# A change to a kernel

A Trainium2 kernel in raw Bass. Each change is traced through the code before it is run; then its result is given, and at the end why.

## The inputs

From the reference program:

~~~python
D_MODEL = 1024
BATCH = 1
SEQ = 512
DEPTH = 2
DEC_BATCH = 8
DEC_SEQ = 8
PAST_LEN = 4096
PAGE_SIZE = 128
N_MIXERS = 2
N_HEADS = 4
DK = D_MODEL // 8
DV = D_MODEL // 4
QK_W = N_HEADS * DK
V_W = N_HEADS * DV
CONV_W = 4
GATE_RANK = 16
GLA_NORMALIZER = 16.0
D_FF = ((8 * D_MODEL // 3 + 255) // 256) * 256
MLSTM_CHUNK = 64
GLA_CHUNK = 32
N_MLSTM = (DEPTH + 1) // 2
N_GLA = DEPTH // 2
EPS = 1e-6
kernel_name = 'hybrid_mlstm_gla_macaron_step'
_drawn_inputs = setup_inputs
def setup_inputs(seed: int = 0) -> dict:
    key = jax.random.key(seed)
    ks = jax.random.split(key, 24)
    nrm = lambda k, shape, s: jax.random.normal(k, shape, jnp.float32) * s
    mlstm_in_w = 2 * QK_W + 2 * V_W + 2 * N_HEADS
    gla_in_w = 2 * QK_W + 2 * V_W + GATE_RANK
    f_bias = jnp.linspace(3.0, 6.0, N_HEADS, dtype=jnp.float32)[None, :] + nrm(ks[15], (N_MLSTM, N_HEADS), 0.01)
    return {
        'x_prompt': nrm(ks[0], (BATCH, SEQ, D_MODEL), 1.0),
        'x_sample': nrm(ks[1], (DEC_BATCH, DEC_SEQ, D_MODEL), 1.0),
        'state_mlstm_C': nrm(ks[2], (N_MLSTM, DEC_BATCH, N_HEADS, DK, DV), 0.5),
        'state_mlstm_n': nrm(ks[3], (N_MLSTM, DEC_BATCH, N_HEADS, DK), 0.5),
        'state_mlstm_m': nrm(ks[4], (N_MLSTM, DEC_BATCH, N_HEADS), 0.5),
        'state_mlstm_conv': nrm(ks[5], (N_MLSTM, DEC_BATCH, CONV_W - 1, 2 * QK_W), 1.0),
        'state_gla_S': nrm(ks[6], (N_GLA, DEC_BATCH, N_HEADS, DK, DV), 0.5),
        'norm_w': 1.0 + nrm(ks[7], (DEPTH, 3, D_MODEL), 0.02),
        'final_norm_w': 1.0 + nrm(ks[8], (D_MODEL,), 0.02),
        'ffn_w_gate': nrm(ks[9], (DEPTH, 2, D_MODEL, D_FF), D_MODEL ** -0.5),
        'ffn_w_up': nrm(ks[10], (DEPTH, 2, D_MODEL, D_FF), D_MODEL ** -0.5),
        'ffn_w_down': nrm(ks[11], (DEPTH, 2, D_FF, D_MODEL), D_FF ** -0.5),
        'mlstm_w_in': nrm(ks[12], (N_MLSTM, D_MODEL, mlstm_in_w), D_MODEL ** -0.5),
        'mlstm_conv_w': nrm(ks[13], (N_MLSTM, CONV_W, 2 * QK_W), CONV_W ** -0.5),
        'mlstm_conv_b': nrm(ks[14], (N_MLSTM, 2 * QK_W), 0.01),
        'mlstm_b_i': nrm(ks[16], (N_MLSTM, N_HEADS), 0.1),
        'mlstm_b_f': f_bias,
        'mlstm_hnorm_w': 1.0 + nrm(ks[17], (N_MLSTM, V_W), 0.02),
        'mlstm_w_out': nrm(ks[18], (N_MLSTM, V_W, D_MODEL), V_W ** -0.5),
        'gla_w_in': nrm(ks[19], (N_GLA, D_MODEL, gla_in_w), D_MODEL ** -0.5),
        'gla_w_a2': nrm(ks[20], (N_GLA, GATE_RANK, QK_W), GATE_RANK ** -0.5),
        'gla_b_a': nrm(ks[21], (N_GLA, QK_W), 0.01),
        'gla_hnorm_w': 1.0 + nrm(ks[22], (N_GLA, V_W), 0.02),
        'gla_w_out': nrm(ks[23], (N_GLA, V_W, D_MODEL), V_W ** -0.5),
    }
def setup_inputs(seed=0):
    import zlib
    import numpy as np
    out = dict(_drawn_inputs(seed))
    spreads = {}
    factors = {'final_norm_w': 2.995, 'mlstm_hnorm_w': 3.27, 'gla_b_a': 8.0, 'gla_hnorm_w': 6.328}
    for name, (base, spread) in spreads.items():
        noise = np.random.default_rng([zlib.crc32(name.encode()), seed]).standard_normal(out[name].shape)
        drawn = base * np.exp(spread * noise) if base else spread * noise
        out[name] = __import__('jax').numpy.asarray(drawn.astype(out[name].dtype))
    for name, factor in factors.items():
        out[name] = (out[name] * factor).astype(out[name].dtype)
    return out
~~~

## The kernel

This version passes the check below. Parts that the changes do not touch are left out, as marked.

~~~python
import concourse.bass as bass
from concourse import mybir
from contextlib import ExitStack
import numpy as np
D_MODEL = 1024
SEQ, DEC_BATCH, DEC_SEQ = 512, 8, 8
N_HEADS, DK, DV = 4, 128, 256
CONV_W = 4
GATE_RANK = 16
GLA_NORMALIZER = 16.0
D_FF = 2816
EPS = 1e-6
P = 128
SAMPLE = DEC_BATCH * DEC_SEQ
TOK = SAMPLE + SEQ
HALF_TOK = TOK // 2
# ... lines 17 to 20 left out
TILE_AT = [0] + [SAMPLE + P * c for c in range(N_CH)]
# ... lines 22 to 30 left out
def schedule():
    out, pair, hidden, seven = [], 0, 0, 0
    for layer in range(2):
        for part in ("a", "mixer", "b"):
            norm = 3 * layer + ("a", "mixer", "b").index(part)
            if part == "mixer":
                for kind, pairs in (("QK", 4), ("MIX", 8), ("OUT", 4)):
                    out.append(dict(kind=kind, pairs=pairs, base=pair, mixer=layer, norm=norm, k=KT_X))
                    pair += pairs
                continue
# ... lines 41 to 49 stand in the diff
    return out, pair
PHASES, N_PAIRS = schedule()
def constants():
    s, t = np.arange(P)[:, None], np.arange(P)[None, :]
    ident = np.eye(P, dtype=np.float32)
    ones = np.ones((P, P), np.float32)
    causal = np.where(s <= t, 0.0, NEG).astype(np.float32)
    same = (s // DEC_SEQ == t // DEC_SEQ) & (s <= t)
    causal_s = np.where(same, 0.0, NEG).astype(np.float32)[:, :SAMPLE]
# ... lines 59 to 74 left out
GATES = F_AT + N_HEADS
G_LOW = KT_X * GATES
# ... lines 77 to 88 left out
def program(nc, io):
# ... lines 90 to 92 left out
    with ctx:
        def sb(name, shape, dt=f32):
            return ctx.enter_context(nc.sbuf_tensor(name, shape, dt))
        def sem(name):
            return ctx.enter_context(nc.semaphore(name))
# ... lines 98 to 107 left out
        th_hi = inner.enter_context(nc.sbuf_tensor("th_hi", [P, 4, 4, HALF_TOK], f32r))
        inner.close()
        v_tok = sb("v_tok", [P, TT, N_HEADS * DV])
        scratch = sb("scratch", [P, 10, TOK])
# ... lines 112 to 139 left out
        th_lo = inner.enter_context(nc.sbuf_tensor("th_lo", [P, 4, 4, HALF_TOK], f32r))
# ... lines 141 to 156 left out
        def T(i):
            return scratch[:, i, :]
        def T2(i):
            return scratch[:, i:i + 2, :]
# ... lines 161 to 179 left out
        def conv_out_at(m):
            at = (m % 3) * (N_HEADS * TOK // 3)
            return og[:, N_HEADS:KT_X, :].rearrange("p a n -> p (a n)")[:, at:at + CONV_OUT]
# ... lines 183 to 190 left out
        def late_weights(tensor, pp, blk, n):
            at = (2 * (pp - 2) + blk) * n
            return tensor[:, :, :].rearrange("p k n -> p (k n)")[:, at:at + n]
        def unit(buf, half, u):
            return buf[:, 2 * half + u // 2, u % 2 * UNIT:(u % 2 + 1) * UNIT]
        def raw_tiles(half, blk, odd):
            return raw[:, 2 * half + blk, :].rearrange("p (k o n) -> p k o n", o=2, n=P)[:, :, odd, :]
# ... lines 198 to 202 left out
        FIRST, SECOND = slice(0, HALF_TOK), slice(HALF_TOK, TOK)
        P1_COPY, U2_COPY, U4_COPY = T(3)[:, FIRST], T(3)[:, SECOND], T(4)[:, FIRST]
# ... lines 205 to 207 left out
        norm_in, const_in, state_in, state_out, out_done = (sem(n) for n in (
            "norm_in", "const_in", "state_in", "state_out", "out_done"))
# ... lines 210 to 215 left out
        even_ready, u_sum, u_hi_done, u_lo_done, gate_ready, up_ready = (sem(n) for n in (
            "even_ready", "u_sum", "u_hi_done", "u_lo_done", "gate_ready", "up_ready"))
# ... lines 218 to 242 left out
        final_ready, dve_chain, act_chain = sem("final_ready"), sem("dve_chain"), sem("act_chain")
# ... lines 244 to 247 left out
        def _(sp):
            def block_source(ph, i, s):
                if ph["kind"] == "G":
                    w = io["w_gate"] if s % 2 == 0 else io["w_up"]
                    m = ph["ffn"] * (D_FF // P) + ph["k0"] + 2 * i + s // 2
                    return w[bass.ds(m, 1), :, :]
                if ph["kind"] == "D":
                    m = ph["ffn"] * KT_X + 4 * i + s
# ... lines 256 to 280 left out
            def mlstm_loads(base):
# ... lines 282 to 284 left out
                for row, src in enumerate((T(6), T(7), T(3))):
# ... lines 286 to 350 left out
            for j, ph in enumerate(PHASES):
# ... lines 352 to 366 left out
        def _(pe):
            def split_product(out, w_pair, x_pair, first, last):
                (wh, wl), (xh, xl) = w_pair, x_pair
                for j, (a, b) in enumerate(((wh, xh), (wh, xl), (wl, xh))):
                    for o, c in out:
                        ins = nc.tensor.matmul(o, a, b[:, c] if c is not None else b,
                                               start=first and j == 0, stop=last and j == 2)
                return ins
            def src_waits(ph):
                if ph["kind"] == "D":
                    return [(0, hl_ready, ph["hidden"] - 1), (ph["k"] - 1, hl_ready, ph["hidden"])]
# ... lines 378 to 406 left out
            def seven_pair(ph, i, half):
                m = 2 * i + half
                pair, w, b = ph["base"] + m, ph["seven"] + m, 4 * half
                even, odd = (lambda buf, k: buf[:, 2 * k, :]), (lambda buf, k: buf[:, 2 * k + 1, :])
                def product(u, bank, right, first):
                    for k in range(KT_X // 2):
                        ws = slice(k * P, (k + 1) * P)
                        wh, wl = unit(w_hi, half, u)[:, ws], unit(w_lo, half, u)[:, ws]
                        xh, xl = right(k)
                        for j, (left, b_) in enumerate(((wh, xh), (wh, xl), (wl, xh))):
                            ins = nc.tensor.matmul(ps[:, bank, FIRST], left, b_, start=first and k == 0 and j == 0,
                                                   stop=k == KT_X // 2 - 1 and j == 2, skip_group_check=True)
                    return ins
                def x_tiles(pick, c):
                    return lambda k: (half_of(pick(xn_hi, k), c), half_of(pick(xn_lo, k), c))
                def t_tiles(t):
                    return lambda k: (th_hi[:, t, k, :], th_lo[:, t, k, :])
                if ph["group"]:
                    pe.wait_ge(t_lo_done, 8 * (ph["ffn"] + 1))
                else:
                    pe.wait_ge(u_lo_done, 4 * (ph["ffn"] + 1))
                pe.wait_ge(unit_lo, 5 * w + 1)
                product(0, b + 1, x_tiles(even, 0), True).then_inc(product_done, 1)
                pe.wait_ge(lo_done, 2 * pair + 1)
                product(1, b, x_tiles(odd, 0), True).then_inc(product_done, 1)
                pe.wait_ge(unit_lo, 5 * w + 2)
                pe.wait_ge(copy_done, 3 * w + 1)
                product(2, b + 1, t_tiles(1), False).then_inc(product_done, 1)
                pe.wait_ge(unit_lo, 5 * w + 3)
                product(3, b + 2, t_tiles(2), True).then_inc(product_done, 1)
                pe.wait_ge(unit_lo, 5 * w + 4)
                pe.wait_ge(copy_done, 3 * w + 2)
                product(0, b + 1, t_tiles(0), False).then_inc(product_done, 1)
                pe.wait_ge(lo_done, 2 * pair + 2)
                product(1, b + 3, t_tiles(3), True).then_inc(product_done, 1)
                pe.wait_ge(unit_lo, 5 * w + 5)
                pe.wait_ge(copy_done, 3 * w + 3)
                return product(2, b + 1, x_tiles(odd, 1), False)
# ... lines 445 to 452 left out
            def phase(ph):
                consumer = ph["kind"] == "G" and ph["group"] == 0
                def iteration(i, first_norm=False, bank_wait=True, by_bank=(), seven=()):
                    for half in range(2):
                        pair = ph["base"] + 2 * i + half
                        if bank_wait:
                            pe.wait_ge(psum_free, pair - 1)
                        ins = seven_pair(ph, i, half) if half in seven else feature_pair(ph, i, half, half in by_bank)
                        if first_norm and half == 0:
                            ins = token_sums(ph["norm"])
                        ins.then_inc(pe_done, 1)
# ... lines 464 to 470 stand in the diff
                        iteration(i, seven=(0, 1) if ph["kind"] == "G" else ())
            def pairwise(bank, bank_s, left, right):
                for c in range(N_CH):
                    ts = slice(SAMPLE + c * P, SAMPLE + (c + 1) * P)
                    ins = nc.tensor.matmul(ps[:, bank, c * P:(c + 1) * P], left[:, ts], right[:, ts],
                                           start=True, stop=True)
                if bank_s is not None:
                    ins = nc.tensor.matmul(ps[:, bank_s, 0:P], left[:, 0:P], right[:, 0:P], start=True, stop=True)
# ... lines 479 to 499 left out
            def sample_pieces(mixer, h, bank):
                def at(i, n):
# ... lines 502 to 505 left out
                return at
            def early_gates(mixer, base):
                pe.wait_ge(psum_free, base)
                pe.wait_ge(gate_lo_done, 1)
                for k in range(KT_X):
                    at = k * GATES if mixer == 0 else G_LOW + k * GATE_RANK
                    gs = slice(at, at + P)
# ... lines 513 to 516 left out
            def mix_qk(ph):
                base, mixer = ph["base"], ph["mixer"]
                def decay_logits(h, bank):
                    for j, (a, b) in enumerate(PIECES):
# ... lines 521 to 550 left out
            def rstd_columns(ph):
# ... lines 552 to 554 left out
                for tt, at in enumerate(TILE_AT):
                    ins = nc.tensor.matmul(ps[:, 3, tt:tt + 1], rstd[0:1, at:at + P], ones[0:1, 0:1],
                                           start=True, stop=True)
                ins.then_inc(rt_done, 1)
            def o_part(ph, h, blk, kh, piece=None):
# ... lines 560 to 570 left out
                for k in range(4 * kh, 4 * kh + 4):
# ... lines 572 to 574 left out
                    if piece is not None:
                        piece(k % 4, 4)
            def v_tile(ph, h, tt, piece=None):
# ... lines 578 to 587 left out
                out, at = ps[:, tt // 2, (tt % 2) * 256:(tt % 2) * 256 + 256], TILE_AT[tt]
                for k in range(KT_X):
                    ws = slice(k * P, (k + 1) * P)
                    xs = slice(at, at + P)
                    for j, (a, b) in enumerate(((xn_hi, w_hi), (xn_lo, w_hi), (xn_hi, w_lo))):
# ... lines 593 to 599 left out
                    if piece is not None:
# ... lines 601 to 635 left out
            def mlstm_mix(ph):
                base = ph["base"]
                def gate_columns():
                    pe.wait_ge(rexp_done, 1)
                    pe.wait_ge(psum_free, base)
                    for tt, at in enumerate(TILE_AT):
                        n = P if tt else SAMPLE
                        for j, r in enumerate((4, 5)):
                            ins = nc.tensor.matmul(ps[0:n, 7, 8 * tt + 4 * j:8 * tt + 4 * j + 4],
                                                   T(r)[0:N_HEADS, at:at + n], ident[0:N_HEADS, 0:N_HEADS],
# ... lines 646 to 738 left out
            def first_out(ph, sums, tails):
# ... lines 740 to 745 left out
                sums()
# ... lines 747 to 752 left out
            def gla_mix(ph):
# ... lines 754 to 833 left out
                for h in range(2):
                    at = 1 if h == 0 else 2
                    o_part(ph, h + 1, 0, 0)
                    updates_of(h), level(h + 2, at)
                    o_part(ph, h + 1, 0, 1)
                    level(h + 2, at + 1)
                    o_part(ph, h + 1, 1, 0, sample_part(h, 4))
                    level(h + 2, at + 2)
                    o_part(ph, h + 1, 1, 1)
                    sample_updates_of(h, 0, 4), level(h + 2, at + 3)
                    v_tile(ph, h + 1, 0)
                    sample_updates_of(h, 1, 4), level(h + 2, at + 4)
                    v_tile(ph, h + 1, 1)
                    prompt_out(h), level(h + 2, at + 5)
# ... lines 848 to 887 left out
            def last_down(ph):
                base, n = ph["base"], ph["k"] * P
                def sums(c):
# ... lines 891 to 909 left out
                pe.wait_ge(hl_ready, ph["hidden"] - 1)
                piece(0, early)
                piece(1, early)
                pe.wait_ge(hl_ready, ph["hidden"])
                piece(0, last).then_inc(pe_done, 1)
                piece(1, last).then_inc(pe_done, 1)
                for j in range(2, 8):
                    pe.wait_ge(psum_free, base + j - 2)
                    piece(j, range(ph["k"])).then_inc(pe_done, 1)
                    if j == 4:
                        sums(0)
                sums(1)
# ... lines 922 to 934 left out
        def _(act):
            chain = [0]
            def own(ins):
                chain[0] += 1
                ins.then_inc(act_chain, 1)
                act.wait_ge(act_chain, chain[0])
            def split(ph, i, half, first=False):
# ... lines 942 to 944 left out
                for blk in range(2):
                    slot = 2 * half + blk
                    act.wait_ge(raw_full[slot], 8 * (pair - half) + 16)
                    nc.scalar.activation(w_hi[:, slot, :], raw[:, slot, :], ACT.Copy).then_inc(hi_done, 1)
            def split_next(j, i, half):
                ph = PHASES[j]
                if half == 0:
                    split(ph, i, 1, first=j == 0 and i is 0)
                elif isinstance(i, int) and 2 * i + 2 == ph["pairs"]:
                    if j + 1 < len(PHASES):
                        split(PHASES[j + 1], 0, 0)
                else:
                    split(ph, i + 1, 0)
            def unit_high(half, u, src):
                return nc.scalar.activation(by_tile(unit(w_hi, half, u)), src, ACT.Copy)
            def weights_high(ph, i, half):
                pair = ph["base"] + 2 * i + half
                act.wait_ge(pe_done, pair - 1)
                act.wait_ge(raw_full[2 * half], 8 * (pair - half) + 16)
                unit_high(half, 0, raw_tiles(half, 0, 0)).then_inc(unit_hi, 1)
                unit_high(half, 1, raw_tiles(half, 0, 1)).then_inc(hi_done, 1)
            def sums_high(ph, i, half):
                w = ph["seven"] + 2 * i + half
                act.wait_ge(sum_ready, 4 * w + 3)
                unit_high(half, 2, by_tile(S2)).then_inc(unit_hi, 1)
                unit_high(half, 3, by_tile(S3)).then_inc(unit_hi, 1)
            def product_copy(dst, half):
                return nc.scalar.activation(dst, ps[:, 4 * half + 1, FIRST], ACT.Copy).then_inc(copy_done, 1)
            def seven_start(ph, i, half):
                w = ph["seven"] + 2 * i + half
                act.wait_ge(product_done, 6 * w + 1)
                product_copy(P1_COPY, half)
                unit_high(half, 0, by_tile(S1)).then_inc(unit_hi, 1)
            def seven_rest(j, ph, i, half, last):
                pair, w = ph["base"] + 2 * i + half, ph["seven"] + 2 * i + half
# ... lines 980 to 985 left out
                if not last:
                    weights_high(ph, *step(i, half))
# ... lines 988 to 991 left out
                else:
                    sums_high(ph, *step(i, half))
            def seven_rows(ph, i, half, last):
                m = 2 * i + half
                w, pair, q = ph["seven"] + m, ph["base"] + m, ph["hidden"] + m
                if ph["group"]:
                    act.wait_ge(part_ready, 4 * w + 1)
                    nc.scalar.activation(T(0)[:, FIRST], T(0)[:, FIRST], ACT.Silu)
                    act.wait_ge(pe_done, pair + 1)
                    nc.scalar.activation(T(0)[:, SECOND], ps[:, 4 * half + 1, FIRST], ACT.Silu).then_inc(gate_done, 1)
                else:
                    act.wait_ge(gate_ready, ph["scaled"] + m + 1)
                    nc.scalar.activation(T(0), T(0), ACT.Silu).then_inc(gate_done, 1)
                if not last:
                    seven_start(ph, *step(i, half))
                act.wait_ge(psum_free, pair + 1)
                nc.scalar.activation(h_hi[:, bass.ds(m, 1), :].rearrange("p o t -> p (o t)"), T(2), ACT.Copy)\
                    .then_inc(hh_done, 1)
            def t_high(ph, pp):
                n = 8 * ph["ffn"] + 2 * pp
                act.wait_ge(t_ready, n + 1)
                nc.scalar.activation(xn_hi[:, 2 * pp:2 * pp + 2, :], T2(3), ACT.Copy).then_inc(t_hi_done, 1)
                act.wait_ge(t_ready, n + 2)
                nc.scalar.activation(th_hi[:, :, pp, :], T2(5).rearrange("p a (c n) -> p (a c) n", c=2), ACT.Copy)\
                    .then_inc(t_hi_done, 1)
            def xn_high(norm, m):
                nc.scalar.activation(xn_hi[:, m, :], x[:, m, :], ACT.Copy, scale=norm_w[:, norm, m:m + 1])\
                    .then_inc(xn_hi_done, 1)
            def squares(norm, pp):
                if pp >= 2:
                    act.wait_ge(ssq_done, 4 * norm + pp - 1)
                nc.scalar.activation(T2(5) if pp == 0 else T2(3), x[:, 2 * pp:2 * pp + 2, :], ACT.Square)\
# ... lines 1024 to 1027 left out
            def evac_g(ph, i, half, between=None):
                m = 2 * i + half
                q = ph["plain"] + m
                act.wait_ge(tg_ready, q + 1)
                nc.scalar.activation(T(0), T(0), ACT.Silu).then_inc(silu_done, 1)
                if between:
                    between()
                act.wait_ge(h_ready, q + 1)
                nc.scalar.activation(h_hi[:, bass.ds(m, 1), :].rearrange("p o t -> p (o t)"), T(2), ACT.Copy)\
                    .then_inc(hh_done, 1)
            def u_even(ph, pp):
                act.wait_ge(ssq_done, 4 * ph["norm"] + 3)
                if pp >= 2:
                    act.wait_ge(u_sum, 4 * ph["ffn"] + pp - 1)
                nc.scalar.activation(T(3 + pp % 2), x[:, 2 * pp, :], ACT.Copy,
# ... lines 1043 to 1049 stand in the diff
                def seven_half(i, half, last=False):
                    seven_rest(j, ph, i, half, last)
                    seven_rows(ph, i, half, last)
                if ph["group"]:
                    seven_start(ph, 0, 0)
                    with act.Fori(0, n - 1) as i:
                        seven_half(i, 0)
                        seven_half(i, 1)
                else:
                    split_next(j, 0, 0)
                    u_even(ph, 0)
                    u_even(ph, 1)
                    u_high(ph, 0)
# ... lines 1063 to 1081 stand in the diff
            def d_phase(j, ph):
                for pp in range(4):
                    if pp == 3 and not ph["last"]:
                        weights_high(PHASES[j + 1], 0, 0)
                        sums_high(PHASES[j + 1], 0, 0)
                    else:
                        split_next(j, pp // 2, pp % 2)
                    if ph["group"] == 0:
                        for n in ((0, 1), (2,), (3,), ())[pp]:
# ... lines 1091 to 1098 left out
            def gates_copy(mixer):
                act.wait_ge(gates_done, mixer + 1)
                n, dst = (GATES, T(8)) if mixer == 0 else (GATE_RANK, T(2))
                nc.scalar.activation(two(dst[0:n, :]), ps[0:n, 4:6, 0:HALF_TOK], ACT.Copy).then_inc(gates_copied, 1)
            def mlstm_conv(base):
                def first_tap(m):
# ... lines 1105 to 1114 left out
                    nc.scalar.activation(conv_out[:, w, 0, :], buf[:, CONV_OUT:CONV_ALL], ACT.Copy)
                    nc.scalar.activation(conv_out[:, w, 1:, :], conv_seq(buf)[:, :, DEC_SEQ:CONV_S], ACT.Copy)\
# ... lines 1117 to 1123 left out
            def mlstm_qk(j, ph):
# ... lines 1125 to 1133 left out
                own(nc.scalar.activation(T(5)[R], T(5)[R], ACT.Exp))
# ... lines 1135 to 1153 left out
            def take_stage(mixer, h, bank):
                u = N_HEADS * mixer + h
                act.wait_ge(stage_done, u + 1)
                nc.scalar.activation(staged(mixer), ps[:, bank, :].rearrange("p (i n) -> p i n", n=DV), ACT.Copy)\
                    .then_inc(stage_taken, 1)
            def sample_squares(mixer, h, bank):
                act.wait_ge(ht_s_ready, N_HEADS * mixer + h + 1)
                nc.scalar.activation(T2(5)[:, :, 0:SAMPLE], two(ps[:, bank, 0:2 * SAMPLE]), ACT.Square)\
                    .then_inc(hsq_s_done, 1)
            def prompt_squares(mixer, h):
                act.wait_ge(ht_ready, N_HEADS * mixer + h + 1)
                nc.scalar.activation(T2(5)[:, :, SAMPLE:TOK], ps[:, 4:6, :], ACT.Square).then_inc(hsq_done, 1)
            def high_values(mixer, h):
# ... lines 1167 to 1171 left out
                for r in (0, SAMPLE):
                    nc.scalar.activation(vs_hi[r:r + SAMPLE, :], v_tok[0:SAMPLE, 0, h * DV:(h + 1) * DV], ACT.Copy)\
                        .then_inc(vs_hi_done, 1)
            def root(mixer, h):
                act.wait_ge(hvar_ready, N_HEADS * mixer + h + 1)
                own(nc.scalar.activation(T(9), T(9), ACT.Ln))
                nc.scalar.activation(T(9), T(9), ACT.Exp, scale=-0.5).then_inc(hr_ready, 1)
            def high(mixer, h):
                act.wait_ge(y_ready, N_HEADS * mixer + h + 1)
                nc.scalar.activation(y_hi_of(h), T2(7), ACT.Copy).then_inc(y_hi, 1)
# ... lines 1182 to 1244 left out
            def decay_parts(heads):
                for h in heads:
# ... lines 1247 to 1250 left out
                    for j, (a, b) in enumerate(PIECES):
# ... lines 1252 to 1258 left out
                own(ins)
# ... lines 1260 to 1265 left out
            def gla_qk(j, ph):
                for pp in range(4):
                    split_next(j, pp // 2, pp % 2)
# ... lines 1269 to 1313 left out
            def mix_out(j, ph):
                norm = ph["norm"] + 1
                for pp in range(4):
                    if pp:
                        split_next(j, pp // 2, pp % 2)
# ... lines 1319 to 1322 left out
            def last_down(j, ph):
                base, n = ph["base"], ph["k"] * P
                def late_split(pp):
                    act.wait_ge(pe_done, base)
                    for blk in range(2):
                        slot = 2 * (pp % 2) + blk
                        act.wait_ge(raw_full[slot], 8 * (base + 2) + 16)
                        nc.scalar.activation(late_weights(xn_hi, pp, blk, n), raw[:, slot, 0:n], ACT.Copy)\
                            .then_inc(hi_done, 1)
                def half_squares(i):
# ... lines 1333 to 1336 left out
                    nc.scalar.activation(half_of(T2(5) if pp == 0 else T2(3), c), half_of(x[:, 2 * pp:2 * pp + 2, :], c),
# ... lines 1338 to 1352 left out
            nc.scalar.activation(rstd[SAMPLE:P, 0:1], vs_lo[SAMPLE:P, 0:1].bitcast(f32), ACT.Copy)
# ... lines 1354 to 1364 left out
            nc.scalar.activation(gate_hi[:, :], gate_raw, ACT.Copy).then_inc(gate_hi_done, 1)
            act_phases = {"G": g_phase, "D": d_phase, "OUT": mix_out}
            act_mixers = {"QK": (mlstm_qk, gla_qk), "MIX": (mlstm_mix, gla_mix)}
            for j, ph in enumerate(PHASES):
# ... lines 1369 to 1375 left out
        def _(pool):
            G = nc.gpsimd
            G.memset(vs_lo[SAMPLE:P, :].bitcast(f32), 0.0).then_inc(zero_done, 1)
            for u in range(2 * N_HEADS):
# ... lines 1380 to 1385 left out
                G.tensor_tensor(vs_lo[0:SAMPLE, :], v_tok[0:SAMPLE, 0, hs], vs_hi[0:SAMPLE, :].bitcast(f32), ALU.subtract)\
# ... lines 1387 to 1390 left out
                G.tensor_tensor(k_hl[SAMPLE:P, :], k_tok_s[:, :], k_hl[0:SAMPLE, :].bitcast(f32), ALU.subtract)\
# ... lines 1392 to 1402 left out
        def _(dve):
            V = nc.vector
            chain = [0]
            def own(ins):
                chain[0] += 1
                ins.then_inc(dve_chain, 1)
                dve.wait_ge(dve_chain, chain[0])
            def split(ph, i, half, blocks=range(2)):
                pair = ph["base"] + 2 * i + half
                for blk in blocks:
                    slot = 2 * half + blk
                    dve.wait_ge(hi_done, 2 * pair + blk + 1)
                    V.tensor_tensor(w_lo[:, slot, :], raw[:, slot, :], w_hi[:, slot, :].bitcast(f32),
                                    ALU.subtract).then_inc(lo_done, 1)
            def split_next(j, i, half):
                ph = PHASES[j]
                if half == 0:
                    split(ph, i, 1)
                elif isinstance(i, int) and 2 * i + 2 == ph["pairs"]:
                    if j + 1 < len(PHASES):
                        split(PHASES[j + 1], 0, 0)
                else:
                    split(ph, i + 1, 0)
            def unit_low(half, u, src):
                return V.tensor_tensor(by_tile(unit(w_lo, half, u)), src, by_tile(unit(w_hi, half, u)).bitcast(f32),
                                       ALU.subtract)
            def sum_3(ph, i, half):
# ... lines 1430 to 1432 left out
                V.tensor_tensor(by_tile(S3), raw_tiles(half, 0, 0), raw_tiles(half, 1, 0), ALU.subtract)\
                    .then_inc(sum_ready, 1)
            def sum_1(ph, i, half):
                w = ph["seven"] + 2 * i + half
# ... lines 1437 to 1440 left out
            def sum_2(ph, i, half):
                dve.wait_ge(sum_ready, 4 * (ph["seven"] + 2 * i + half) + 2)
                V.tensor_tensor(by_tile(S2), by_tile(S1), raw_tiles(half, 0, 0), ALU.subtract).then_inc(sum_ready, 1)
            def sum_4(ph, i, half):
                m = 2 * i + half
                dve.wait_ge(sum_ready, 4 * (ph["seven"] + m) + 3)
                V.tensor_tensor(by_tile(S4), raw_tiles(half, 0, 1), by_tile(S2), ALU.subtract).then_inc(sum_ready, 1)
                dve.wait_ge(hi_done, 2 * (ph["base"] + m) + 1)
                unit_low(half, 1, raw_tiles(half, 0, 1)).then_inc(lo_done, 1)
            def sums_low(ph, i, half):
                w = ph["seven"] + 2 * i + half
# ... lines 1452 to 1455 left out
            def part(dst, half, bank, copy):
                return V.tensor_tensor(dst, ps[:, 4 * half + bank, FIRST], copy, ALU.add).then_inc(part_ready, 1)
            def rows_scale(ph, i, half):
                m = 2 * i + half
                dve.wait_ge(part_ready, 4 * (ph["seven"] + m) + 4)
                V.tensor_tensor(T(0)[:, FIRST], T(0)[:, FIRST], rstd[:, FIRST], ALU.mult)
                dve.wait_ge(pe_done, ph["base"] + m + 1)
                V.tensor_tensor(T(0)[:, SECOND], ps[:, 4 * half + 1, FIRST], rstd[:, SECOND], ALU.mult)\
                    .then_inc(gate_ready, 1)
                V.tensor_tensor(T(1), T(1), rstd[:, :], ALU.mult).then_inc(up_ready, 1)
            def rows_product(ph, i, half):
                m = 2 * i + half
                w = ph["seven"] + m
                dve.wait_ge(gate_done, w + 1)
                if ph["group"]:
                    dve.wait_ge(part_ready, 4 * w + 4)
                else:
                    dve.wait_ge(up_ready, ph["scaled"] + m + 1)
                V.tensor_tensor(T(2), T(0), T(1), ALU.mult).then_inc(psum_free, 1)
            def rows_low(ph, i, half):
                m = 2 * i + half
                dve.wait_ge(psum_free, ph["base"] + m + 1)
                dve.wait_ge(hh_done, ph["hidden"] + m + 1)
                hh = h_hi[:, bass.ds(m, 1), :].rearrange("p o t -> p (o t)").bitcast(f32)
                V.tensor_tensor(h_lo[:, bass.ds(m, 1), :].rearrange("p o t -> p (o t)"), T(2), hh, ALU.subtract)\
                    .then_inc(hl_ready, 1)
            def seven_pair(j, ph, i, half, before, last):
                pair, w = ph["base"] + 2 * i + half, ph["seven"] + 2 * i + half
                after = step(i, half)
                if before and ph["group"] == 0:
                    rows_scale(ph, *before)
                if not last:
                    dve.wait_ge(unit_lo, 5 * w + 3)
                    sum_3(ph, *after)
                if before:
                    rows_product(ph, *before)
                dve.wait_ge(sum_ready, 4 * w + 4)
                dve.wait_ge(unit_hi, 5 * w + 4)
                unit_low(half, 0, by_tile(S1)).then_inc(unit_lo, 1)
                if before:
                    rows_low(ph, *before)
                dve.wait_ge(hi_done, 2 * pair + 2)
                unit_low(half, 1, raw_tiles(half, 1, 1)).then_inc(lo_done, 1)
                dve.wait_ge(copy_done, 3 * w + 1)
                dve.wait_ge(product_done, 6 * w + 2)
                part(T(0)[:, FIRST], half, 0, P1_COPY)
                dve.wait_ge(unit_hi, 5 * w + 5)
                unit_low(half, 2, by_tile(S4)).then_inc(unit_lo, 1)
                if not last:
                    dve.wait_ge(unit_lo, 5 * w + 4)
                    sum_1(ph, *after)
                    sum_2(ph, *after)
                dve.wait_ge(copy_done, 3 * w + 2)
                dve.wait_ge(product_done, 6 * w + 4)
                part(T(4)[:, SECOND], half, 2, U2_COPY)
                if not last:
                    dve.wait_ge(unit_lo, 5 * w + 5)
                    sum_4(ph, *after)
                dve.wait_ge(copy_done, 3 * w + 3)
                part(T(1)[:, SECOND], half, 2, U4_COPY)
                if last:
                    split(PHASES[j + 1], 0, 0, (0,))
                else:
                    sums_low(ph, *after)
                dve.wait_ge(product_done, 6 * w + 6)
                dve.wait_ge(part_ready, 4 * w + 2)
# ... lines 1522 to 1542 stand in the diff
                dve.wait_ge(u_sum, n + 1)
# ... lines 1544 to 1550 stand in the diff
                n = 8 * ph["ffn"] + 2 * pp
                xs = slice(2 * pp, 2 * pp + 2)
                even, odd = T(3), T(4)
                if pp:
                    dve.wait_ge(t_lo_done, n)
                own(V.tensor_tensor(T2(3), xn_hi[:, xs, :].bitcast(f32), xn_lo[:, xs, :].bitcast(f32), ALU.add))
                V.tensor_tensor(T2(3), T2(3), bcast_mid(rstd[:, :], 2), ALU.mult).then_inc(t_ready, 1)
                dve.wait_ge(t_ready, n + 1)
                own(V.tensor_tensor(T(5)[:, FIRST], even[:, SECOND], even[:, FIRST], ALU.subtract))
                V.tensor_tensor(T(6)[:, FIRST], odd[:, SECOND], even[:, SECOND], ALU.subtract)
                own(V.tensor_tensor(T(5)[:, SECOND], odd[:, SECOND], T(5)[:, FIRST], ALU.subtract))
                V.tensor_tensor(T(6)[:, SECOND], odd[:, FIRST], T(5)[:, SECOND], ALU.subtract).then_inc(t_ready, 1)
                dve.wait_ge(t_hi_done, n + 1)
                V.tensor_tensor(xn_lo[:, xs, :], T2(3), xn_hi[:, xs, :].bitcast(f32), ALU.subtract)\
# ... lines 1565 to 1567 left out
                V.tensor_tensor(th_lo[:, :, pp, :], T2(5).rearrange("p a (c n) -> p (a c) n", c=2),
                                th_hi[:, :, pp, :].bitcast(f32), ALU.subtract).then_inc(t_lo_done, 1)
            def xn_low(norm, m):
                dve.wait_ge(xn_hi_done, KT_X * norm + m + 1)
                V.scalar_tensor_tensor(xn_lo[:, m, :], x[:, m, :], norm_w[:, norm, m:m + 1],
                                       xn_hi[:, m, :].bitcast(f32), ALU.mult, ALU.subtract).then_inc(xn_ready, 1)
            def add_squares(norm, pp):
                dve.wait_ge(sq_done, 4 * norm + pp + 1)
                if pp:
                    if pp > 1:
                        dve.wait_ge(ssq_done, 4 * norm + pp - 1)
                    V.tensor_tensor(T2(5), T2(5), T2(3), ALU.add).then_inc(ssq_done, 1)
# ... lines 1580 to 1582 left out
            def norm_variance():
                own(V.tensor_scalar(T(7).rearrange("p (j n) -> p j n", j=3), ps[:, 0:3, HALF_TOK:HALF_TOK + 192],
# ... lines 1585 to 1589 left out
            def evac_g(ph, i, half):
                m = 2 * i + half
                q = ph["plain"] + m
                pair = ph["base"] + m
                b = 4 * half
                V.tensor_tensor(cut2(T(0)), ps[:, b:b + 2, 0:HALF_TOK], cut2(rstd[:, :]), ALU.mult)\
                    .then_inc(tg_ready, 1)
                V.tensor_tensor(cut2(T(1)), ps[:, b + 2:b + 4, 0:HALF_TOK], cut2(rstd[:, :]), ALU.mult)\
                    .then_inc(psum_free, 1)
                dve.wait_ge(psum_free, pair + 1)
                dve.wait_ge(silu_done, q + 1)
                V.tensor_tensor(T(2), T(0), T(1), ALU.mult).then_inc(h_ready, 1)
                dve.wait_ge(hh_done, ph["hidden"] + m + 1)
                hh = h_hi[:, bass.ds(m, 1), :].rearrange("p o t -> p (o t)").bitcast(f32)
                V.tensor_tensor(h_lo[:, bass.ds(m, 1), :].rearrange("p o t -> p (o t)"), T(2), hh, ALU.subtract)\
                    .then_inc(hl_ready, 1)
            def g_phase(j, ph):
                n = ph["pairs"] // 2
                if ph["group"]:
                    seven_pair(j, ph, 0, 0, None, False)
                    seven_pair(j, ph, 0, 1, (0, 0), False)
                    with dve.Fori(1, n - 1) as i:
# ... lines 1612 to 1631 stand in the diff
                    rows_scale(ph, n - 1, 1)
                rows_product(ph, n - 1, 1)
                rows_low(ph, n - 1, 1)
            def add_to_x(ph, pp, scale, final):
                dve.wait_ge(pe_done, ph["base"] + pp + 1)
                b = 4 * (pp % 2)
                xs = x[:, 2 * pp:2 * pp + 2, :].rearrange("p m (c n) -> p (m c) n", c=2)
                ins = V.scalar_tensor_tensor(xs, ps[:, b:b + 4, 0:HALF_TOK], scale, xs, ALU.mult, ALU.add)
# ... lines 1640 to 1642 left out
            def d_phase(j, ph):
                for pp in range(4):
# ... lines 1645 to 1651 left out
                    else:
                        split_next(j, pp // 2, pp % 2)
                    if ph["group"] == 0:
# ... lines 1655 to 1665 left out
            def log_sigmoid_out(out, z, t):
                return V.scalar_tensor_tensor(out, z, 0.0, t, ALU.min, ALU.subtract)
            def row_logits():
# ... lines 1669 to 1672 left out
                own(V.tensor_tensor(z, raw_f, rstd[F_AT:F_AT + N_HEADS, :], ALU.mult))
                V.tensor_scalar(ig, ig, gate_bias[:, 0:1], None, ALU.add)
                own(V.tensor_scalar(z, z, gate_bias[:, 1:2], None, ALU.add))
                log_sigmoid_in(z, t).then_inc(rz_ready, 1)
            def row_sums():
# ... lines 1678 to 1680 left out
                own(log_sigmoid_out(z, z, t))
                b, g = t, z
                own(V.tensor_tensor_scan(b, reset[R], z, 0.0, ALU.mult, ALU.add))
                own(V.tensor_tensor(g, ig, b, ALU.subtract))
                own(V.tensor_copy(d0[:, 0:SAMPLE], g[:, 0:SAMPLE]))
                own(V.tensor_tensor(samples(d0)[:, :, 0], samples(g)[:, :, 0], m_in[:, :], ALU.max))
                own(V.memset(d0[:, SAMPLE:], 0.0))
                own(V.tensor_copy(chunks(d0)[:, 1:, 0], chunks(b)[:, 0:N_CH - 1, P - 1]))
            def row_maxima():
# ... lines 1690 to 1693 left out
                own(V.tensor_tensor_scan(big_m[:, SAMPLE:], d0[:, SAMPLE:], g[:, SAMPLE:], 0.0, ALU.add, ALU.max))
                own(V.tensor_tensor(tmp[:, 0:N_CH], chunks(big_m)[:, :, P - 1], chunks(b)[:, :, P - 1], ALU.add))
# ... lines 1696 to 1700 left out
                own(V.tensor_copy(chunks(w_row)[:, 1:, :], bcast(tmp[:, 0:N_CH - 1], P)))
                V.tensor_scalar(m_row, big_m, -1.0, None, ALU.mult)
                V.tensor_tensor(w_row, w_row, big_m, ALU.subtract)
                own(V.scalar_tensor_tensor(floor, b, -1.0, big_m, ALU.mult, ALU.subtract))
                V.tensor_scalar(floor, floor, LOG_D_MAX, None, ALU.min)
                for part, n in ((samples, DEC_SEQ), (chunks, P)):
                    ins = V.tensor_tensor(part(sc), part(g), bcast(part(big_m)[:, :, n - 1], n), ALU.subtract)
# ... lines 1708 to 1720 left out
            def taps(m):
                dve.wait_ge(tap_done, m + 1)
                out, w = conv_out_at(m), m // 2 + N_HEADS * (m % 2)
                for tap in range(1, CONV_W):
                    ins = V.scalar_tensor_tensor(out, conv_buf[:, m % 4, tap:tap + CONV_OUT],
                                                 conv_w[:, w, tap:tap + 1], out, ALU.mult, ALU.add)
                    if tap < CONV_W - 1:
                        own(ins)
# ... lines 1729 to 1758 left out
            def gla_qk(j, ph):
                for pp in range(4):
                    split_next(j, pp // 2, pp % 2)
# ... lines 1762 to 1802 left out
            def prompt_states(mixer, h):
                for c in range(N_CH):
# ... lines 1805 to 1812 left out
                    if c < N_CH - 1:
                        own(ins)
                return ins
            def take_sample(mixer, h, bank):
# ... lines 1817 to 1821 left out
                V.tensor_tensor(T2(7)[:, :, 0:SAMPLE], two(ps[:, bank, 0:2 * SAMPLE]),
                                og[:, 2 * h:2 * h + 2, 0:SAMPLE], ALU.mult).then_inc(ht_s_ready, 1)
            def take_prompt(mixer, h):
# ... lines 1825 to 1827 left out
                V.tensor_tensor(T2(7)[:, :, SAMPLE:TOK], ps[:, 4:6, :], og[:, 2 * h:2 * h + 2, SAMPLE:TOK],
# ... lines 1829 to 1844 left out
            def low(mixer, h):
                dve.wait_ge(y_hi, N_HEADS * mixer + h + 1)
                V.tensor_tensor(y_lo_of(h), T2(7), y_hi_of(h).bitcast(f32), ALU.subtract).then_inc(y_lo, 1)
            def mlstm_mix(j, ph):
# ... lines 1849 to 1856 left out
                def exponents(h):
# ... lines 1858 to 1861 left out
                    for c in range(N_CH):
                        at = TILE_AT[1 + c]
                        ins = V.scalar_tensor_tensor(e[:, c * P:(c + 1) * P], bc_m[:, at:at + P],
# ... lines 1865 to 1884 left out
                def take_updates(h):
# ... lines 1886 to 1890 left out
                    own(prompt_states(0, h))
                    for c in range(N_CH):
                        upd = ps[:, 6, c:c + 1]
                        if c == 0:
                            own(V.tensor_copy(n_state[:, 0:1], upd))
                        else:
                            own(V.scalar_tensor_tensor(n_state[:, c:c + 1], n_state[:, c - 1:c],
# ... lines 1898 to 1900 left out
                    own(V.tensor_tensor(n_out[:, h, 1:], n_in[:, h, :], decays[:, h, 0:DEC_BATCH], ALU.mult))
# ... lines 1902 to 1975 left out
            def gla_mix(j, ph):
# ... lines 1977 to 2039 left out
                for h in range(2):
                    at = 1 if h == 0 else 2
                    split_at(V_AT[1][h + 1])
                    take_updates(h), take_level(h + 2, at)
                    take_o(ph, h + 1, 0)
                    take_level(h + 2, at + 1)
                    take_sample(1, h, 4), take_level(h + 2, at + 2)
                    take_o(ph, h + 1, 1)
                    take_sample_updates(1, h, 0, 4), take_level(h + 2, at + 3)
                    split_at(V_AT[1][h + 1] + 1)
                    take_sample_updates(1, h, 1, 4), take_level(h + 2, at + 4)
                    take_v(ph, h + 1, 0)
                    take_prompt(1, h), take_level(h + 2, at + 5)
# ... lines 2053 to 2089 left out
            def mix_out(j, ph):
                norm = ph["norm"] + 1
                for pp in range(4):
                    if pp:
                        split_next(j, pp // 2, pp % 2)
# ... lines 2095 to 2098 left out
            def last_down(j, ph):
                base, n = ph["base"], ph["k"] * P
                def late_split(pp):
                    for blk in range(2):
                        slot = 2 * (pp % 2) + blk
                        dve.wait_ge(hi_done, 2 * (base + pp) + blk + 1)
                        V.tensor_tensor(late_weights(xn_lo, pp, blk, n), raw[:, slot, 0:n],
                                        late_weights(xn_hi, pp, blk, n).bitcast(f32), ALU.subtract).then_inc(lo_done, 1)
# ... lines 2107 to 2112 left out
                def half_sum(i):
                    c, pp = i // 4, i % 4
                    dve.wait_ge(sq_done, 4 * (N_NORMS - 1) + i + 1)
                    if pp:
                        if pp > 1:
                            dve.wait_ge(ssq_done, SSQ_LAST + 4 * c + pp - 1)
                        t = half_of(T2(5), c)
                        V.tensor_tensor(t, t, half_of(T2(3), c), ALU.add).then_inc(ssq_done, 1)
# ... lines 2121 to 2124 left out
                def half_variance(c):
                    t = half_of(T(7), c)
                    dve.wait_ge(fsum_done, c + 1)
                    own(V.tensor_scalar(t, ps[:, 6 + c, 0:HALF_TOK], 1.0 / D_MODEL, EPS, ALU.mult, ALU.add))
# ... lines 2129 to 2163 left out
            V.tensor_tensor(gate_lo[:, :], gate_raw, gate_hi[:, :].bitcast(f32), ALU.subtract).then_inc(gate_lo_done, 1)
# ... lines 2165 to 2225 left out
    for group in (arrays, small):
# ... lines 2227 to 2247 left out
~~~

## The check

Each version is built for the chip and then run in the instruction-level simulator with its race detector on. The run must end, and the outputs must be finite and agree with the reference within bounds. A version can fail by a data race, a semaphore race, a deadlock, NaN or inf, wrong values, a read of memory that it has not written, or a refusal by the build. The simulator fills memory that was never written with NaN and refuses most reads of bytes that still belong to an earlier tile. The race detector takes semaphore waits and drains, with what follows from them, as order. Queue order serves between TensorE's matmuls and transposes, except in the row-tile case below; on another engine it does not order a compute instruction's write after an earlier compute instruction's read, whatever the distance. It also counts as data races, when nothing orders them, two engines on one PSUM bank and 32-partition quadrant, reads included; two matmuls from different row tiles of one tiling mode into one bank and quadrant; and two Pool instructions in which different Q7 cores both read or both write the same 16 partitions, the cores being counted from each operand's start partition. A wait on an engine's compute instruction covers its earlier compute instructions. Most reads of SBUF or PSUM bytes last written under another tensor's name are refused, padding included.

## Change 1, to the kernel above

~~~diff
--- before.py
+++ after.py
@@ -41,9 +41,9 @@
             ffn = 2 * layer + (part == "b")
             for g, (k0, k) in enumerate(GROUPS):
                 out.append(dict(kind="G", pairs=k, base=pair, ffn=ffn, norm=norm, k=KT_X, k0=k0,
-                                group=g, hidden=hidden, seven=seven - (0 if g else 5), plain=5 * ffn,
-                                scaled=3 * ffn - 5))
-                pair, hidden, seven = pair + k, hidden + k, seven + (k if g else k - 5)
+                                group=g, hidden=hidden, seven=seven - (0 if g else 4), plain=4 * ffn,
+                                scaled=4 * ffn - 4))
+                pair, hidden, seven = pair + k, hidden + k, seven + (k if g else k - 4)
                 out.append(dict(kind="D", pairs=4, base=pair, ffn=ffn, norm=norm, k=k, k0=k0,
                                 group=g, hidden=hidden, last=g == len(GROUPS) - 1))
                 pair += 4
@@ -464,7 +464,7 @@
                 if consumer:
                     iteration(0, first_norm=True, bank_wait=ph["base"] > 0, by_bank=(1,))
                     iteration(1)
-                    iteration(2, seven=(1,))
+                    iteration(2, seven=(0, 1))
                     iteration(3, seven=(0, 1))
                 else:
                     with pe.Fori(0, ph["pairs"] // 2) as i:
@@ -1043,7 +1043,7 @@
                                      scale=norm_w[:, ph["norm"], 2 * pp:2 * pp + 1]).then_inc(even_ready, 1)
             def u_high(ph, pp):
                 act.wait_ge(u_sum, 4 * ph["ffn"] + pp + 1)
-                nc.scalar.activation(th_hi[:, :, pp, :], T2(0).rearrange("p a (c n) -> p (a c) n", c=2), ACT.Copy)\
+                nc.scalar.activation(th_hi[:, :, pp, :], T2(5).rearrange("p a (c n) -> p (a c) n", c=2), ACT.Copy)\
                     .then_inc(u_hi_done, 1)
             def g_phase(j, ph):
                 n = ph["pairs"] // 2
@@ -1063,19 +1063,18 @@
                     norm_root(ph["norm"])
                     evac_g(ph, 0, 0)
                     split_next(j, 0, 1)
+                    u_even(ph, 2)
+                    u_high(ph, 1)
                     evac_g(ph, 0, 1)
                     split_next(j, 1, 0)
-                    u_even(ph, 2)
-                    u_high(ph, 1)
-                    evac_g(ph, 1, 0)
-                    split_next(j, 1, 1)
                     u_even(ph, 3)
                     u_high(ph, 2)
-                    evac_g(ph, 1, 1)
+                    evac_g(ph, 1, 0)
+                    weights_high(ph, 2, 0)
                     u_high(ph, 3)
-                    weights_high(ph, 2, 1)
-                    sums_high(ph, 2, 1)
-                    evac_g(ph, 2, 0, lambda: seven_start(ph, 2, 1))
+                    sums_high(ph, 2, 0)
+                    evac_g(ph, 1, 1, lambda: seven_start(ph, 2, 0))
+                    seven_half(2, 0)
                     seven_half(2, 1)
                 seven_half(n - 1, 0)
                 seven_half(n - 1, 1, last=True)
@@ -1522,21 +1521,22 @@
                 part(T(1)[:, FIRST], half, 3, T(4)[:, SECOND])
                 if last:
                     split(PHASES[j + 1], 0, 0, (1,))
-            def sums_early(ph, i, half):
+            def sums_early(ph, i, half, pp):
                 sum_3(ph, i, half)
                 sum_1(ph, i, half)
                 sum_2(ph, i, half)
+                u_low(ph, pp)
                 sum_4(ph, i, half)
                 sums_low(ph, i, half)
             def u_sums(ph, pp):
                 n = 4 * ph["ffn"] + pp
                 even, odd, w_odd = T(3 + pp % 2), x[:, 2 * pp + 1, :], norm_w[:, ph["norm"], 2 * pp + 1:2 * pp + 2]
                 dve.wait_ge(even_ready, n + 1)
-                own(V.tensor_tensor(T(0)[:, FIRST], even[:, SECOND], even[:, FIRST], ALU.subtract))
-                V.scalar_tensor_tensor(T(1)[:, FIRST], odd[:, SECOND], w_odd, even[:, SECOND], ALU.mult, ALU.subtract)
-                own(V.scalar_tensor_tensor(T(0)[:, SECOND], odd[:, SECOND], w_odd, T(0)[:, FIRST], ALU.mult,
+                own(V.tensor_tensor(T(5)[:, FIRST], even[:, SECOND], even[:, FIRST], ALU.subtract))
+                V.scalar_tensor_tensor(T(6)[:, FIRST], odd[:, SECOND], w_odd, even[:, SECOND], ALU.mult, ALU.subtract)
+                own(V.scalar_tensor_tensor(T(5)[:, SECOND], odd[:, SECOND], w_odd, T(5)[:, FIRST], ALU.mult,
                                            ALU.subtract))
-                V.scalar_tensor_tensor(T(1)[:, SECOND], odd[:, FIRST], w_odd, T(0)[:, SECOND], ALU.mult,
+                V.scalar_tensor_tensor(T(6)[:, SECOND], odd[:, FIRST], w_odd, T(5)[:, SECOND], ALU.mult,
                                        ALU.subtract).then_inc(u_sum, 1)
             def u_low(ph, pp):
                 n = 4 * ph["ffn"] + pp
@@ -1544,7 +1544,7 @@
                 dve.wait_ge(u_hi_done, n + 1)
                 if pp == 0 and ph["ffn"] % 2:
                     dve.wait_ge(state_out, 32 * N_HEADS * (ph["ffn"] // 2 + 1))
-                V.tensor_tensor(th_lo[:, :, pp, :], T2(0).rearrange("p a (c n) -> p (a c) n", c=2),
+                V.tensor_tensor(th_lo[:, :, pp, :], T2(5).rearrange("p a (c n) -> p (a c) n", c=2),
                                 th_hi[:, :, pp, :].bitcast(f32), ALU.subtract).then_inc(u_lo_done, 1)
                 dve.wait_ge(u_lo_done, n + 1)
             def t_sums(ph, pp):
@@ -1612,20 +1612,23 @@
                         seven_pair(j, ph, i, 0, (i - 1, 1), False)
                         seven_pair(j, ph, i, 1, (i, 0), False)
                 else:
-                    for m, sums in enumerate((0, None, 1, 2, 3)):
+                    for m in range(4):
                         i, half = m // 2, m % 2
-                        if m < 4:
+                        if m < 3:
                             split_next(j, i, half)
-                        if sums is not None:
-                            u_sums(ph, sums)
-                            u_low(ph, sums)
-                        if m == 4:
-                            sums_early(ph, 2, 1)
+                        if m == 2:
+                            u_low(ph, 1)
+                        u_sums(ph, m)
+                        if m in (0, 2):
+                            u_low(ph, m)
+                        if m == 3:
+                            sums_early(ph, 2, 0, m)
                         dve.wait_ge(pe_done, ph["base"] + m + 1)
                         if m == 0:
                             norm_rstd(ph["norm"])
                         evac_g(ph, i, half)
-                    seven_pair(j, ph, 2, 1, None, False)
+                    seven_pair(j, ph, 2, 0, None, False)
+                    seven_pair(j, ph, 2, 1, (2, 0), False)
                 seven_pair(j, ph, n - 1, 0, (n - 2, 1), False)
                 seven_pair(j, ph, n - 1, 1, (n - 1, 0), True)
                 if ph["group"] == 0:
~~~

### Trace

1. The diff in order.
- `schedule()`: the plain pairs of a group-0 "G" phase go from 5 to 4 (`seven`, `plain`, `scaled`).
- PE `phase`: `iteration(2, seven=(0, 1))`, so pair base+4 becomes a seven-product pair in banks 0 to 3.
- ACT `u_high`: reads `T2(5)` instead of `T2(0)`.
- ACT `g_phase`: new order of `u_even`, `u_high`, `weights_high`, `sums_high`; `seven_start(ph, 2, 0)` runs inside `evac_g(ph, 1, 1)`; `seven_half(2, 0)` is added.
- DVE `sums_early`: `u_low(ph, pp)` sits between `sum_2` and `sum_4`.
- DVE `u_sums`/`u_low`: T(0), T(1) become T(5), T(6).
- DVE `g_phase`: four plain pairs, some `u_low` calls delayed, and `seven_pair` for (2,0) and (2,1).

2. Do the semaphore bases agree? Iterations 0 to 3 give 8 pairs in group 0.
- Four are now plain, so `k - 4` = 4 are seven-product pairs.
- With m = 4, `seven + m` is the old running count, since `seven - 4` was stored.
- `plain=4 * ffn` gives q = 0..3 for ffn 0 and 4..7 for ffn 1, matching four `tg_ready` increments each.
- `scaled + m + 1` at m = 4 is 4·ffn + 1, and at m = 7 it is 4·ffn + 4. `rows_scale` runs for (2,0), (2,1), (3,0), (3,1), which is four increments. The counts close.

3. Can the first two plain pairs deadlock?
- DVE m = 0: split of pair 1, `u_sums(0)`, `u_low(0)`, `pe_done` base+1, rstd, evacuation. ACT has issued `u_even(0)`, `u_even(1)` and `u_high(0)` before `norm_root`, so these waits are met.
- DVE m = 1: split of pair 2, `u_sums(1)`, evacuation, with `u_low(1)` delayed. ACT does `split_next(j, 0, 1)`, `u_even(2)` (needs `u_sum` 4·ffn+1), `u_high(1)` (needs 4·ffn+2), then `evac_g(0, 1)`. DVE supplies `u_sum` 2 before it waits for `silu_done`. No cycle.

4. A middle trip, m = 2.
- DVE splits pair 3, runs `u_low(1)`, which waits for `u_hi_done` n+1 and ends in `dve.wait_ge(u_lo_done, n + 1)`, then `u_sums(2)`.
- `even_ready` 3 was given by ACT earlier. `u_high(2)` follows `u_even(3)`, whose threshold is `u_sum` 4·ffn+2, already reached.
- Overwriting T(5) and T(6) is safe here: the ACT read is covered by `u_hi_done` and the DVE read by `u_lo_done`.

5. The last plain trip, m = 3.
- DVE does `u_sums(3)`, `sum_3`, `sum_1`, `sum_2`, `u_low(3)`, `sum_4`, `sums_low`.
- ACT `weights_high(ph, 2, 0)` waits for `pe_done` base+3, so pair 2 has left the half-0 weights. It then runs `u_high(3)`, and `sums_high` waits for `sum_ready` 4w+3, which three sums supply.
- `sum_4` waits for `hi_done` 2·pair+1 from `weights_high`. No circular wait appears. The places of S1 to S4 and the first lines of `sum_3` and `sum_1` are left out.

6. Does `seven_start(ph, 2, 0)` inside the evacuation of pair 3 wait for something behind it?
- It needs `product_done` 6w+1. PE needs `psum_free` base+3 (pairs 0 to 2 evacuated), `u_lo_done` 4·(ffn+1) and `unit_lo` 5w+1.
- The first two hold before `evac_g(ph, 1, 1)`; the third belongs to `sum_1`, partly left out, which also precedes it.
- PE then uses banks 0 to 3 while DVE reads banks 4 to 7 for pair 3. The banks are disjoint.
- `P1_COPY` writes T(3) FIRST. Its last reader is `u_sums(2)`, and ACT has waited for `u_sum` 4 through `u_high(3)`.

7. Is `seven_pair(j, ph, 2, 0, None, False)` safe over T(0)?
- `evac_g` reads T(0) and T(1) for `h_ready`, then waits for `hh_done`, which ACT gives after `h_ready`. Writing T(0) FIRST is ordered.
- The next call has `before` = (2, 0), so `rows_scale`, `rows_product` and `rows_low` run for pair 4. This matches `seven_half(2, 0)` on ACT.

8. Who used T(5) and T(6) before `u_sums(0)`?
- `squares` writes `T2(5)` for pp = 0, and `add_squares` accumulates: `V.tensor_tensor(T2(5), T2(5), T2(3), ALU.add).then_inc(ssq_done, 1)`, for pp = 1, 2, 3.
- That is three increments per norm, yet the thresholds step by 4·norm. A fourth increment therefore exists, in or near the left-out lines 1580 to 1582, after the third addition. The two accumulated halves T(5) and T(6) still need a reader at that point, either a DVE addition or the PE's `token_sums`.

9. What orders that reader before the new write `own(V.tensor_tensor(T(5)[:, FIRST], ...))`?
- `u_sums(0)` waits for `even_ready` n+1. ACT issued that increment after `act.wait_ge(ssq_done, 4 * ph["norm"] + 3)`, the third addition only. That threshold protects T(3), not a later read of T(5) and T(6).
- The other wait in front is `hi_done` in `split_next(j, 0, 0)`. It is fed by ACT copies of pair 1's weights, and the printed part names only `raw_full`. Nothing printed carries the fourth `ssq_done` to DVE.
- The wait that would prove the token sums finished is `dve.wait_ge(pe_done, ph["base"] + m + 1)` at m = 0, since `token_sums` carries that increment. It stands after `u_sums(ph, 0)` and `u_low(ph, 0)`.

10. Could DVE's in-order queue close it if the reader is a DVE addition? The check says that on engines other than TensorE queue order does not order a write after an earlier read. If PE reads T(5), or a result folded into T(5), the overlap is between two engines and equally open. The old code wrote T(0) and T(1) here, which this chain does not use.

11. Weighing.
- Counts, bank use and the ACT/DVE interleaving close. No new operand leaves SBUF or PSUM in an illegal way.
- The exposed access is the first `u_sums` of each FFN, writing T(5) and T(6) behind a wait that covers only the third sum of squares and before the wait on the token sums.
- An unseen wait at lines 1580 to 1582 could close it. The printed lines do not, so a data race is the forecast, with overwritten norm sums as its later effect.

Verdict before the run: it fails with a data race (chance of passing: 35 in 100).

### Result

The version failed with a data race.

~~~text
RaceCondition: Single-core race (core 0)
WRITE(scratch) without proper synchronization with prior op READ(scratch) which is PE instruction #97, but this WRITE is only synchronized with PE instructions through #0.
Prior Instruction I-1582 :  PE Matmult wait:S[const_in]>=176 out=[dt.float32@ps_set+288:[[4096, 128], [1, 192]]] in=[dt.float32@scratch_set+2880:[[5760, 128], [1, 192]], dt.float32@cst_set+128:[[1096, 128], [1, 128]]] start_tensor_calc=True stop_tensor_calc=True tile_size=(128, 128) tile_position=(0, 0) 
Current Instruction I-16823 : DVE TensorTensor wait:S[even_ready]>=1 out=[dt.float32@scratch_set+2880:[[5760, 128], [1, 288]]] in=[dt.float32@scratch_set+2016:[[5760, 128], [1, 288]], dt.float32@scratch_set+1728:[[5760, 128], [1, 288]]] op=AluOpType.subtract  update:S[dve_chain]++1
~~~

## Trying a fix

Step 9 found it: scratch+2880 is 5·576, T(5); PE #97 is the token sums' first matmul, and DVE I-16823 is `u_sums(ph, 0)`, holding only `even_ready` 1. A repair needs the pair's `pe_done` before that first write, with `norm_rstd` left behind `u_sums`.

~~~diff
--- before.py
+++ after.py
@@ -1619,4 +1619,6 @@
                         if m == 2:
                             u_low(ph, 1)
+                        if m == 0:
+                            dve.wait_ge(pe_done, ph["base"] + 1)
                         u_sums(ph, m)
                         if m in (0, 2):
~~~

`token_sums` carries the pair's `pe_done`, so the wait covers every PE read of T(5) in all four group-0 phases. The split of pair 1 stays in front, and the first pair needs no u sum, so no cycle should arise; ACT's `u_high(ph, 0)` merely waits. No count changes. The remaining risk is a second fault behind this one: S4 or the variance work may share T(5) or T(6), and SP's load order is left out. Chance of passing: 82 in 100.

The patched version passed the check.

The run confirms that the earlier `pe_done` wait ends the race and makes no deadlock; it was not run on a chip. This cures the fault and keeps the change, giving up the overlap of `u_sums(ph, 0)` and `u_low(ph, 0)` with pair 0's products and token sums. "holding only `even_ready` 1" is too narrow: DVE had also passed the split's `hi_done` waits. "A repair needs" is too strict: slots outside the token sums' chain would serve too, as T(0) and T(1) did before. The first-matmul reading, the claim that the wait covers every PE read of T(5), and the S4 risk rested on left-out lines.

## Why change 1 failed

A write over another engine's operand needs a wait that follows that engine's completion; the check takes semaphore waits, with what follows from them, as order. Before the change T(0) and T(1) kept the first sums off the token sums' operand, and evacuation wrote them behind its own wait.

A chip can be harmed: the Trainium skill's architecture overview calls unsynced concurrent access to the same memory a real hazard. Wrong norm sums are possible there; no chip was run.

The trace in hindsight. The forecast of the trace was right, and step 9 decided it. Steps 8 and 9 rested on left-out lines for the reader of T(5), and step 10 kept both a DVE and a PE reader open. The message settles this: a PE matmul reads T(5) itself, and no unseen wait orders that read before the write. Steps 5 and 6 leaned on unprinted S1 to S4 and on parts of `sum_1` and `sums_low`; the pass of the patched version, which keeps that schedule apart from the earlier wait, bears their finding out in the simulator.

To carry over. When a temporary moves to another scratch slot, list that slot's last readers on every engine, and check that the wait proving those reads complete stands before the first new write, not merely later in the same loop trip.
